# A change to a kernel

A Trainium2 kernel in raw Bass. Each change is traced through the code before it is run; then its result is given, and at the end why.

## The inputs

From the reference program:

~~~python
D_MODEL = 1024
BATCH = 1
SEQ = 256
DEPTH = 2
DEC_BATCH = 8
DEC_SEQ = 1
PAST_LEN = 2048
PAGE_SIZE = 128
D_MIX = D_MODEL
D_CONV = D_MIX // 2
D_LRU = D_MIX - D_CONV
N_LRU_HEADS = 8
LRU_HEAD_DIM = D_LRU // N_LRU_HEADS
SHORT_CONV_W = 3
LRU_CONV_W = 4
LRU_C = 8.0
D_IN = 3 * D_CONV + 2 * D_LRU
N_MEM = 256
N_MEM_HEADS = 4
MEM_HEAD_DIM = D_MODEL // N_MEM_HEADS
D_FF = 2816
N_EXPERTS = 8
TOP_K = 2
D_FF_EXPERT = 1408
N_DENSE = (DEPTH + 1) // 2
N_MOE = DEPTH // 2
EPS = 1e-6
kernel_name = 'hybrid_shortconv_rglru_xattn_moe_step'
~~~

The reference program's inputs, by name, type and shape:

~~~text
x_prompt: float32 [1, 256, 1024]
x_sample: float32 [8, 1, 1024]
state_shortconv: float32 [2, 8, 2, 512]
state_lru_conv: float32 [2, 8, 3, 512]
state_lru_h: float32 [2, 8, 512]
cache_mem_k: float32 [2, 8, 256, 4, 256]
cache_mem_v: float32 [2, 8, 256, 4, 256]
mem_prompt: float32 [1, 256, 1024]
norm_mix: float32 [2, 1024]
w_in: float32 [2, 1024, 2560]
w_short_conv: float32 [2, 3, 512]
w_lru_conv: float32 [2, 4, 512]
b_lru_conv: float32 [2, 512]
w_lru_a: float32 [2, 8, 64, 64]
b_lru_a: float32 [2, 512]
w_lru_x: float32 [2, 8, 64, 64]
b_lru_x: float32 [2, 512]
lru_lambda: float32 [2, 512]
norm_conv_out: float32 [2, 512]
norm_lru_out: float32 [2, 512]
w_mix_out: float32 [2, 1024, 1024]
norm_xattn: float32 [2, 1024]
norm_mem: float32 [2, 1024]
w_q: float32 [2, 1024, 1024]
w_k: float32 [2, 1024, 1024]
w_v: float32 [2, 1024, 1024]
w_o: float32 [2, 1024, 1024]
norm_ffn: float32 [2, 1024]
w_ff_gate: float32 [1, 1024, 2816]
w_ff_up: float32 [1, 1024, 2816]
w_ff_down: float32 [1, 2816, 1024]
w_router: float32 [1, 1024, 8]
w_moe_gate: float32 [1, 8, 1024, 1408]
w_moe_up: float32 [1, 8, 1024, 1408]
w_moe_down: float32 [1, 8, 1408, 1024]
norm_final: float32 [1024]
~~~

## The kernel

This version passes the check below. Parts that the changes do not touch are left out, as marked.

~~~python
import concourse.bass as bass
from concourse import mybir
from contextlib import ExitStack
import numpy as np
D = 1024
KT = D // 128
SEQ, DEC = 256, 8
T = SEQ + DEC
DEPTH = 2
G = 4
NZ = 20
MEM = 256
# ... lines 13 to 15 left out
E, FE = 8, 1408
FET = FE // 128
EPS = 1e-6
AREA = 20392
RAWS = 4
CW = 3072
DNW = 2816
DW = 2048
# ... lines 24 to 29 stand in the diff
SEL = 128 + 2 * 8 + 2
K_OF = ((0, 1, 2, 3), (1, 2, 3))
IN_AT, V_AT, K_AT, MIX_AT, Q_AT, O_AT = (0, 61), (10, 71), (14, 75), (18, 78), (22, 82), (26, 86)
K_NEXT, GU0, DOWN0, DOWN_END, MOE0 = 30, 31, 53, 61, 90
def places(l):
# ... lines 35 to 40 left out
UPW, DNQ = FE // 4, D // 4
# ... lines 42 to 50 left out
def moe_width(u):
    return moe_rows(u)[1] * (D if moe_phase(u)[0] == "down" else FE)
# ... lines 53 to 60 left out
_w = dict(g_mix=8, g_x=8, g_mem=8, g_ffn=8, g_fin=8, w_sc=12, w_lc=16, b_lc=4, b_a=4, b_x=4, lam=4,
          g_co=4, g_lo=4, st_sc=64, st_lc=96, st_h=32)
PK = {}
# ... lines 64 to 70 left out
def build(nc, x_in, mem_in, pk_in, dense_in, gu_in, down_in, moe_in, lru_in, router_in, cache_in,
# ... lines 72 to 76 left out
    with ctx:
        def sb(name, shape, dt=f32):
            return ctx.enter_context(nc.sbuf_tensor(name, shape, dt))
        def sem(name):
            return ctx.enter_context(nc.semaphore(name))
        raw = sb("raw", [128, RAWS, CW])
        whi = [sb(f"whi{i}", [128, HW], f32r) for i in range(4)]
        whi_at = nc.sbuf_base - 16 * HW
        wlo = [sb(f"wlo{i}", [128, HW], f32r) for i in range(4)]
        wlo_at = nc.sbuf_base - 16 * HW
        wcache = [nc.alloc_sbuf_tensor_at(f"wcache{i}{j}", [128, DW], f32, offset=o + 4 * DW * i)
                  for i in range(3) for j, o in enumerate((whi_at, wlo_at))]
        wide = [nc.alloc_sbuf_tensor_at(f"wide{i}", [128, CW], f32, offset=o + 4 * CW * i)
                for i in range(2) for o in (whi_at, wlo_at)]
        x = sb("x", [128, KT, T])
        a_hi = sb("a_hi", [128, KT, T], f32r)
        a_lo = sb("a_lo", [128, KT, T], f32r)
        pk = sb("pk", [128, DEPTH, NPK])
# ... lines 95 to 100 stand in the diff
        spt = sb("spt", [128, 4, DEPTH, G])
        rt = sb("rt", [128, T])
        rstd = sb("rstd", [128, T])
        stat = sb("stat", [128, 64])
        rcol = sb("rcol", [128, 4])
        area = sb("area", [128, AREA])
        probe = nc.sbuf_base
        base = probe - AREA * 4
        def at(name, offset, shape, dt=f32):
# ... lines 110 to 120 left out
        kts = [at(f"kt{i}", o, [128, KT, MEM]) for i, o in enumerate((24576, 16384))]
        vt = at("vt", 32768, [128, MT, D])
        z = at("z", 40960, [128, NZ, T])
        sq = at("sq", 40960, [128, KT, T])
        xc, rg, ig, av = (at(nm, 62080 + 4224 * i, [128, G, T]) for i, nm in enumerate(("xc", "rg", "ig", "av")))
        th = at("th", 40960, [128, G, T])
        hs = at("hs", 45184, [128, G, T])
        hf = at("hf", 71040, [128, KT, T])
# ... lines 129 to 136 left out
        o_s = at("o_s", 75008, [128, D])
# ... lines 138 to 145 left out
        ht = at("ht", 0, [128, 2, 2, D], f32r)
        hts = at("hts", 16384, [128, D], f32r)
# ... lines 148 to 151 left out
        oht = at("oht", 41984, [128, 2, 2, T], f32r)
# ... lines 153 to 156 left out
        sq_f = at("sq_f", 54592, [128, KT, T])
# ... lines 158 to 192 left out
        ps = ctx.enter_context(nc.psum_tensor("ps", [128, 8, 512], f32))
        raw_full = [sem(f"raw_full{i}") for i in range(RAWS)]
        spare_full = [sem(f"spare_full{i}") for i in range(2)]
        tail_full = [sem(f"cache_in_tails{i}") for i in range(2)]
        w_full = [sem(f"cache_in_w{i}") for i in range(6)]
        hi_done, lo_done, pe_done, evac = sem("hi_done"), sem("lo_done"), sem("pe_done"), sem("evac")
        s_mem = [sem(f"mem_in{i}") for i in range(2)]
        s_x = [sem(f"x_in{i}") for i in range(4)]
        s_first, s_gain = sem("first_half_in"), sem("first_params_in")
        s_par, s_lruw, s_small, s_kv, s_y, s_rw = (sem(n) for n in (
            "params_in", "lru_w_in", "small_out", "kv_out", "y_out", "router_in"))
        x_h, x_l, m_h, m_l, rm_done, rc_mm, rc_cp, gate_s = (sem(n) for n in (
            "stage_in_hi", "stage_in_lo", "mem_hi", "mem_lo", "mem_rstd", "mem_rstd_col_mm", "mem_rstd_col",
            "gate_scaled"))
        consts, dve_c = sem("consts"), sem("dve_chain")
        n_sq, n_ss, n_rt, n_h, n_hi, n_lo = (sem(n) for n in (
            "norm_squares", "norm_sum", "norm_root", "norm_scaled", "norm_hi", "norm_lo"))
        xc_done, gates_mm, gates_act, gate_a, u_w, u_sq = (sem(n) for n in (
            "xc_done", "gates_mm", "gates_act", "lru_a_done", "lru_w_done", "lru_root"))
        gelu_done, sm_done, lruw_zero = sem("gelu_done"), sem("small_ready"), sem("lru_w_zero")
        sc_mm, sc_max, sc_exp, sc_nrm, pt_mm, pt_cp, ov_mm, at_hi, at_lo = (sem(n) for n in (
            "score_mm", "score_max", "score_exp", "probs_ready", "probs_t_mm", "probs_t_ready", "attn_mm",
            "attn_hi", "attn_lo"))
        qm_ready, ss_max, ss_exp, ss_nrm, st_mm, st_cp, so_cp, sot_mm = (sem(n) for n in (
            "qm_ready", "s_score_max", "s_score_exp", "s_probs_ready", "s_probs_t_mm", "s_probs_t_ready",
            "s_attn_copied", "s_attn_t_mm"))
        so_half = sem("s_attn_first_heads")
        comb_ready, sp_ready = sem("combine_weights"), sem("softplus_ready")
        n_fold, pool_c, iu_done, sc_done = (sem(n) for n in (
            "norm_squares_folded", "pool_chain", "lru_gated_input", "short_conv_done"))
        cache_used, zeros, cx_done = sem("cache_used"), sem("masks_zeroed"), sem("short_conv_input")
        silu_done, ff_h = sem("silu_done"), sem("ff_h_ready")
        tk_mm, tk_cp, wr_ready, lg_mm, lg_cp, lt_mm, rk_in, rk_mm, route = (sem(n) for n in (
            "tok_major_mm", "tok_major_copied", "router_split", "logits_mm", "logits_copied", "logits_t_mm",
            "rank_in", "rank_mm", "routed"))
        g_in, g_exp, sp_in, sp_exp, ya_done, gs_cp = (sem(n) for n in (
            "gate_diff", "gate_exp", "softplus_in", "softplus_exp", "ya_ready", "slot_gate_ready"))
        oh_ready, ga_mm, ga_cp, oht_mm, oht_cp, small_mm, small_cp = (sem(n) for n in (
            "onehot_ready", "gather_mm", "gather_copied", "onehot_t_mm", "onehot_t_ready", "first_small_mm",
            "first_small_copied"))
        xs_cp, tok_ss, tok_rt, sel_id = (sem(n) for n in (
# ... lines 234 to 239 stand in the diff
        y_t, y_h, y_l, scat_mm, scat_add = (sem(n) for n in (
            "moe_y_moved", "moe_y_hi", "moe_y_lo", "scatter_mm", "scatter_added"))
        class Chain:
            def __init__(self, eng, s):
                self.eng, self.sem, self.n, self.off = eng, s, 0, 0
            def __call__(self, ins):
                ins.then_inc(self.sem, 1)
                self.n += 1
            def wait(self):
                self.eng.wait_ge(self.sem, self.n + self.off)
        SQUARED = ["mix0", "mem", "co0", "lo0", "xattn0", "ffn0", "mix1", "co1", "lo1", "xattn1", "ffn1", "fin"]
        NORMS = [name for name in SQUARED if name != "ffn1"]
        order = {name: i for i, name in enumerate(NORMS)}
        FOLDED = ["mix0", "mem", "co0", "lo0", "xattn0", "ffn0", "mix1", "co1", "lo1", "xattn1", "ffn1"]
        def y_part(buf, e, q):
            return buf[:, 4 * e + q, 0:DQ]
        def moe_slot(j):
            return raw[:, (MOE0 + j) % RAWS] if j < RAWS else wide[j - RAWS][:]
# ... lines 258 to 264 stand in the diff
            return ps[:, 0:2, :].rearrange("p a (k c) -> p (a k) c", c=128)[:, :, 4 * g:4 * g + 100:33]
        block = ctx.enter_context(nc.Block())
        SPLITS = ["g0", "g1", "fin"]
        STAGES = ["mix0", "xattn0", "ffn0", "mix1", "xattn1", "ffn1"]
        GAIN = dict(mix="g_mix", xattn="g_x", ffn="g_ffn")
# ... lines 270 to 274 left out
        def over_pair(row):
            w = row.shape[-1]
            return row[:].unsqueeze(1).to_broadcast([128, 2, w])
# ... lines 278 to 288 left out
        def _(sp):
# ... lines 290 to 326 left out
            for l in range(DEPTH):
# ... lines 328 to 337 left out
                for i, c in enumerate((4, 5, 2, 3)):
# ... lines 339 to 383 left out
            for j in range(4):
                sp.wait_ge(n_h, nh_of("fin", 2 * j + 2))
                sp.dma_start(y_out[:, 2 * j:2 * j + 2], hf[:, 2 * j:2 * j + 2]).then_inc(s_y, 16)
            sp.wait_ge(s_y, 64)
        @block.gpsimd
        def _(pool):
# ... lines 390 to 405 left out
                fold_chain(pool.tensor_tensor(buf[:, 0:2], buf[:, 0:2], buf[:, 2:4], ALU.add))
                fold_chain.wait()
                pool.tensor_tensor(buf[:, 0], buf[:, 0], buf[:, 1], ALU.add).then_inc(n_fold, 1)
            pool.memset(ones[:], 1.0).then_inc(consts, 1)
# ... lines 410 to 415 stand in the diff
            for l in range(DEPTH):
                IN, V, KX, MIX, Q, O = places(l)
                if l:
                    pool.wait_ge(pe_done, 2 * IN)
                pool.memset(lru_w[:], 0.0).then_inc(lruw_zero, 1)
                pool.wait_ge(lruw_zero, l + 1)
                for m in range(2):
                    for half in range(2):
                        q = slice(64 * half, 64 * half + 64)
# ... lines 425 to 466 left out
                if l:
                    for j in range(4):
# ... lines 469 to 475 left out
                        elif j == 1:
# ... lines 477 to 480 left out
            for j in range(2):
                pool.wait_ge(n_sq, sq_of("fin", j + 1))
                fold_chain(pool.tensor_tensor(sq_f[:, 2 * j], sq_f[:, 2 * j], sq_f[:, 2 * j + 1], ALU.add))
            fold_chain.wait()
            pool.tensor_tensor(sq_f[:, 0], sq_f[:, 0], sq_f[:, 2], ALU.add).then_inc(fin_fold, 1)
        @block.scalar
        def _(act):
# ... lines 488 to 505 left out
            def load_table(function, c=0):
                act.activation(warm[:, c:c + 1], epsb[:], function)
            def square(dst, src):
                act.activation(dst, src, ACT.Square).then_inc(n_sq, 1)
# ... lines 510 to 516 stand in the diff
                    act.activation(dst[:, k:k + 2], src(k), ACT.Copy).then_inc(n_hi, 1)
            def stage_hi(name, dst, k):
                act.activation(dst[:, k], x[:, k], ACT.Copy, scale=stage_gain(name, k)).then_inc(x_h, 1)
            def mem_hi(l, ks):
                for k in ks:
                    c = PK["g_mem"] + k
                    act.activation(m_hi[:, k], memn[:, k], ACT.Copy, scale=pk[:, l, c:c + 1]).then_inc(m_h, 1)
# ... lines 524 to 528 left out
            def attn_hi(l, h):
                act.wait_ge(ov_mm, HEADS * l + h + 1)
                act.activation(a_hi[:, HT * h:HT * h + 2, 0:SEQ], ps[:, 2 + h % 2, :].rearrange(
                    "p (a t) -> p a t", a=2), ACT.Copy).then_inc(at_hi, 1)
            act.wait_ge(consts, 4)
            load_table(ACT.Sqrt)
# ... lines 535 to 537 left out
            for j in range(4):
                act.wait_ge(s_x[j], 16)
                for k in (2 * j, 2 * j + 1):
                    stage_hi("mix0", a_hi, k)
# ... lines 542 to 553 left out
            for l in range(DEPTH):
                IN, V, KX, MIX, Q, O = places(l)
                P = pk[:, l, :]
                root(f"mix{l}", 1.0 / D)
# ... lines 558 to 563 left out
                def mem_root():
                    softplus_exp()
                    act.wait_ge(evac, IN + 1)
                    root("mem", 1.0 / D)
# ... lines 568 to 570 left out
                def sigmoids(t0):
                    def body():
                        for t in (t0, t0 + 1):
                            act.wait_ge(gates_mm, G * l + t + 1)
                            act.activation(rg[:, t], ps[:, 4 + 2 * (t % 2), 0:T], ACT.Sigmoid,
                                           bias=P[:, PK["b_a"] + t:PK["b_a"] + t + 1]).then_inc(gates_act, 1)
                            act.activation(ig[:, t], ps[:, 5 + 2 * (t % 2), 0:T], ACT.Sigmoid,
                                           bias=P[:, PK["b_x"] + t:PK["b_x"] + t + 1]).then_inc(gates_act, 1)
                    return body
                def decay():
                    act.wait_ge(gates_act, 2 * G * (l + 1))
                    act.wait_ge(sp_ready, 2)
                    for t in range(G):
                        act.activation(av[:, t], rg[:, t], ACT.Exp, scale=nsp[:, l, 0, t:t + 1])
                        act.activation(th[:, t], rg[:, t], ACT.Tanh, scale=nsp[:, l, 1, t:t + 1]).then_inc(gate_a, 1)
                    act.wait_ge(gate_a, G * (l + 1))
                    act.activation(rg[:], av[:], ACT.Square).then_inc(a_sq, 1)
                def lru_conv_base():
                    act.wait_ge(evac, IN + 2)
                    for t in range(G):
                        act.activation(xc[:, t], z[:, ZL + t], ACT.Identity,
                                       bias=P[:, PK["b_lc"] + t:PK["b_lc"] + t + 1],
                                       scale=P[:, PK["w_lc"] + 12 + t:PK["w_lc"] + 13 + t]).then_inc(conv_base, 1)
                def short_conv_base():
                    act.wait_ge(cx_done, l + 1)
                    for t in range(G):
                        act.activation(z[:, ZX + t], z[:, ZC + t], ACT.Copy,
                                       scale=P[:, PK["w_sc"] + 8 + t:PK["w_sc"] + 9 + t]).then_inc(conv_base, 1)
                def lru_root():
                    act.wait_ge(u_w, 2 * l + 1)
                    act.activation(th[:], th[:], ACT.Sqrt).then_inc(u_sq, 1)
                def gelu():
                    act.wait_ge(evac, IN + 8)
                    act.activation(z[:, ZG:ZG + G], z[:, ZG:ZG + G], ACT.Gelu_apprx_tanh).then_inc(gelu_done, 1)
                    load_table(ACT.Sqrt)
                def softplus_exp():
                    act.wait_ge(sp_in, 1)
                    act.activation(spt[:, 1], spt[:, 0], ACT.Exp, scale=-1.0).then_inc(sp_exp, 1)
# ... lines 609 to 612 left out
                for j, body in ((1, lru_conv_base), (6, short_conv_base)):
                    do[j] = lambda parts=(do.get(j), body): [fn() for fn in parts if fn]
                for j in range(10):
                    step(0, IN + j, do.get(j), split=l or j)
                def valued(j, body=None):
                    def run():
# ... lines 619 to 622 left out
                        for t in range(MT):
                            ins = act.activation(vt[:, t, j * 256:j * 256 + 256], ps[:, 2 * (k % 2) + t, 0:256],
                                                 ACT.Copy, scale=rcol[:, 2 * t:2 * t + 1])
# ... lines 626 to 661 left out
                def exps(h):
                    act.wait_ge(sc_max, HEADS * l + h + 1)
                    for t in range(2):
                        act.activation(pr[h % 2][:, t], ps[:, 4 + h % 2, t * MEM:(t + 1) * MEM], ACT.Exp,
                                       bias=stat[:, 2 * h + t:2 * h + t + 1],
# ... lines 667 to 681 left out
                for g in range(2):
                    act.activation(a_hi[:, :, SEQ + 4 * g:SEQ + 4 * g + 4], sample_out(g), ACT.Copy).then_inc(at_hi, 1)
# ... lines 684 to 696 left out
                def token_major(j):
                    c = slice(256 * j, 256 * j + 256)
# ... lines 699 to 705 left out
                if l:
# ... lines 707 to 711 left out
                    act.activation(rtk[:, 0:2], ps[:, 0, 0:4].rearrange("p (t c) -> p t c", c=2)[:, :, 0], ACT.Sqrt,
                                   bias=epsb[:, 0:1], scale=1.0 / D).then_inc(tok_rt, 1)
                    act.activation(rtk[0:DEC, 2:3], ps[0:DEC, 0, 4:5], ACT.Sqrt, bias=epsb[0:DEC, 0:1],
                                   scale=1.0 / D).then_inc(tok_rt, 1)
                    load_table(ACT.Exp, 1)
                    token_major(3)
                if l == 0:
# ... lines 719 to 727 left out
                    for k in range(KT):
                        stage_hi("ffn0", a_hi, k)
                    step(0, K_NEXT, lambda: root("ffn0", 1.0 / D))
# ... lines 731 to 740 left out
                    load_table(ACT.Sqrt)
                    def down_done(j):
                        def body():
                            act.wait_ge(evac, DOWN0 + j + 1)
                            stage_hi("mix1", a_hi, j)
# ... lines 746 to 750 left out
            def gathered(n, groups, w):
                for g in groups:
                    act.wait_ge(ga_mm, n * 4 + (g + 1))
                    act.activation(xg[:, 2 * g:2 * g + 2, 0:w], ps[:, gather_bank(g), 0:2 * SLOTS].rearrange(
                        "p (a c) -> p a c", a=2)[:, :, 0:w], ACT.Copy).then_inc(ga_cp, 1)
# ... lines 756 to 761 left out
            with act.Fori(0, rounds) as r:
                for p in range(4):
                    it = r * 4 + p
                    def gate(e):
                        act.wait_ge(moe_used, it * PAIR_CHUNKS + (8 * e + 4))
                        if e == 0:
                            act.wait_ge(gs_cp, it + 1)
                            for a in range(GRP):
                                act.activation(sgm[:, a], ps[:, a, 0:UPW], ACT.Silu,
                                               scale=strip_vs[:, p % 2, a, 1:2]).then_inc(m_silu, 1)
                        else:
                            for a in range(HALF):
                                act.activation(sgm[:, a], ps[:, a, 0:UPW], ACT.Silu,
                                               scale=slot_vs[:, p % 2, 1, 1:2]).then_inc(m_silu, 1)
# ... lines 776 to 780 left out
                    def y_hi():
                        act.wait_ge(moe_used, it * PAIR_CHUNKS + 20)
                        b = y_banks(0)[0]
                        act.activation(a_hi[0:CAPS[0], 0:3, 0:DNQ],
                                       ps[0:CAPS[0], b:b + 2, :].rearrange("p b (q c) -> p (b q) c", c=DNQ)[:, 0:3],
                                       ACT.Copy, scale=slot_vs[0:CAPS[0], p % 2, 0, 0:1]).then_inc(y_h, 1)
                    def y_hi_moved():
                        act.wait_ge(y_t, it + 1)
                        act.activation(a_hi[0:CAPS[0], 3, 0:DNQ], yt[0:CAPS[0]], ACT.Copy).then_inc(y_h, 1)
                    def y_hi_halves():
                        act.wait_ge(moe_used, it * PAIR_CHUNKS + 24)
                        b = y_banks(1)[0]
                        for h in range(HALF):
                            q = slice(64 * h, 64 * h + 64)
                            act.activation(a_hi[q, 4 + 2 * h:6 + 2 * h, 0:DNQ],
                                           ps[q, b, :].rearrange("p (q c) -> p q c", c=DNQ), ACT.Copy,
                                           scale=slot_vs[q, p % 2, 1, 0:1]).then_inc(y_h, 1)
# ... lines 798 to 814 left out
            load_table(ACT.Sqrt)
            for j in range(2):
                act.wait_ge(scat_add, rounds * 32 + (2 * j + 2))
                square(sq_f[:, 2 * j:2 * j + 2], x[:, 2 * j:2 * j + 2])
# ... lines 819 to 825 stand in the diff
        @block.vector
        def _(dve):
            chain = Chain(dve, dve_c)
            def col(l, name, i):
                c = PK[name] + i
                return pk[:, l, c:c + 1]
# ... lines 832 to 854 left out
            def root_reciprocal(name, w=T):
                dve.wait_ge(n_rt, order[name] + 1)
                chain.wait()
                chain(dve.reciprocal(rstd[:, 0:w], rt[:, 0:w]))
                chain.wait()
# ... lines 860 to 869 left out
            def mem_lo(l, ks):
                for k in ks:
                    dve.wait_ge(m_h, KT * l + k + 1)
                    dve.scalar_tensor_tensor(out=m_lo[:, k], in0=memn[:, k], scalar=col(l, "g_mem", k),
# ... lines 874 to 878 left out
            stage_lo("mix0", a_hi, a_lo, range(KT))
# ... lines 880 to 886 left out
            def softplus():
# ... lines 888 to 890 left out
                chain(dve.reciprocal(spt[:, 3], spt[:, 2]))
# ... lines 892 to 909 left out
                for i, c in enumerate((-8.0, 8.0)):
                    dve.tensor_scalar(nsp[:, :, i, :], spt[:, 2], c, None, ALU.mult).then_inc(sp_ready, 1)
            def keys(l, j, k):
                return dve.tensor_tensor(kts[l][:, 2 * j:2 * j + 2], banks(k, MEM), over_pair(rstm), ALU.mult)
            for l in range(DEPTH):
# ... lines 915 to 918 left out
                root_reciprocal(f"mix{l}")
# ... lines 920 to 922 left out
                def conv_tap(dst, src, name, state, taps, tap):
                    chain.wait()
                    s = taps - 1 - tap
                    for t in range(G):
                        w = col(l, name, 4 * tap + t)
# ... lines 928 to 960 left out
                def mem_rstd():
                    dve.wait_ge(n_rt, order["mem"] + 1)
                    dve.reciprocal(rstm[:], rt[:, 0:MEM]).then_inc(rm_done, 1)
# ... lines 964 to 982 left out
                def group_norm(name, src, gain):
                    root_reciprocal(name)
                    for k in range(G):
                        dve.scalar_tensor_tensor(out=src[:, k], in0=src[:, k], scalar=col(l, gain, k), in1=rstd[:],
                                                 op0=ALU.mult, op1=ALU.mult).then_inc(n_h, 1)
# ... lines 988 to 1058 left out
                def attn_lo(h):
                    dve.wait_ge(at_hi, 6 * l + h + 1)
                    dve.tensor_tensor(a_lo[:, HT * h:HT * h + 2, 0:SEQ],
                                      ps[:, 2 + h % 2, :].rearrange("p (a t) -> p a t", a=2),
                                      a_hi[:, HT * h:HT * h + 2, 0:SEQ].bitcast(f32), ALU.subtract).then_inc(at_lo, 1)
# ... lines 1064 to 1105 left out
                dve.tensor_tensor(a_lo[:, 6:8, 0:SEQ], ps[:, 3, :].rearrange("p (a t) -> p a t", a=2),
                                  a_hi[:, 6:8, 0:SEQ].bitcast(f32), ALU.subtract).then_inc(at_lo, 1)
# ... lines 1108 to 1141 left out
                if l == 0:
# ... lines 1143 to 1146 left out
                    def gated(off, j, last=False):
                        k = GU0 + j
                        dve.wait_ge(pe_done, off * 2 + (2 * k + 1))
                        dve.tensor_tensor(sg[k % 2][:], ps[:, 2 * (k % 2), 0:T], rstd[:], ALU.mult).then_inc(gate_s, 1)
# ... lines 1151 to 1206 left out
            dve.scalar_tensor_tensor(
                out=oh[:, :, 0:CAPS[0]], in0=iot[:, 0:CAPS[0]].unsqueeze(1).to_broadcast([128, 3, CAPS[0]]), scalar=1.0,
                in1=rk_e[:, :, 0:1].to_broadcast([128, 3, CAPS[0]]), op0=ALU.add, op1=ALU.is_equal).then_inc(oh_ready, 1)
# ... lines 1210 to 1266 left out
            chain(dve.tensor_tensor(m2[:], m2[:], gt[:, :, 2:3].to_broadcast([128, 3, E]), ALU.mult))
# ... lines 1268 to 1274 left out
            for w, i in ((128, slice(0, 2)), (DEC, slice(2, 3))):
# ... lines 1276 to 1279 left out
            for w, i in ((128, slice(0, 2)), (DEC, slice(2, 3))):
# ... lines 1281 to 1292 left out
            def slot_values(n, pair, banks):
                slot_v, strip_v, turned_in = slot_vs[:, pair % 2], strip_vs[:, pair % 2], oht[:, pair % 2]
                dve.wait_ge(oht_mm, n + 1)
                for u, w in ((0, CAPS[0]), (1, 2 * CAPS[1])):
                    got = ps[0:w, banks[u], 0:3 * SEL].rearrange("p (i c) -> p i c", c=SEL)
                    both = got[:, :, 128:128 + 2 * E].rearrange("p i (h c) -> p i h c", c=E)
                    dve.tensor_reduce(slot_v[0:w, u, 0:1], both[:, :, :, 2 * pair + u:2 * pair + u + 1], AX.XYZ, ALU.add)
# ... lines 1300 to 1302 left out
                dve.tensor_copy(strip_v[0:CAPS[0]], slot_v[0:CAPS[0], 0].unsqueeze(1).to_broadcast([CAPS[0], GRP, 2]))
# ... lines 1304 to 1306 left out
                for u, w in ((0, CAPS[0]), (1, 2 * CAPS[1])):
                    got = ps[0:w, banks[u], 0:3 * SEL].rearrange("p (i c) -> p i c", c=SEL)
                    dve.tensor_copy(turned_in[0:w, u, 0:SEQ].rearrange("p (i c) -> p i c", c=128), got[:, 0:2, 0:128])
                    ins = dve.tensor_copy(turned_in[0:w, u, SEQ:T], got[:, 2, 0:DEC])
                ins.then_inc(oht_cp, 2)
            rounds = dve.value_load(cnt_i[0:1, 0:1], min_val=1, max_val=3)
            with dve.Fori(0, rounds) as r:
                for p in range(4):
                    it = r * 4 + p
                    def hidden(e):
# ... lines 1317 to 1328 left out
                        else:
                            for a in range(HALF):
                                dve.wait_ge(m_silu, it * (GRP + HALF) + (GRP + a + 1))
                                for h in range(HALF):
                                    q, c = slice(64 * h, 64 * h + 64), UPW * (2 * h + a)
# ... lines 1334 to 1346 left out
                    def y_out():
# ... lines 1348 to 1352 left out
                        dve.scalar_tensor_tensor(
                            out=a_lo[0:96, 0:3, 0:DNQ],
                            in0=ps[0:96, b:b + 2, :].rearrange("p b (q c) -> p (b q) c", c=DNQ)[:, 0:3],
                            scalar=slot_v[0:96, 0, 0:1], in1=a_hi[0:96, 0:3, 0:DNQ].bitcast(f32),
                            op0=ALU.mult, op1=ALU.subtract).then_inc(y_l, 1)
                        y_move(2).then_inc(y_t, 1)
                        dve.wait_ge(y_h, it * 4 + 2)
                        dve.tensor_tensor(a_lo[0:96, 3, 0:DNQ], yt[0:96], a_hi[0:96, 3, 0:DNQ].bitcast(f32),
                                          ALU.subtract).then_inc(y_l, 1)
                    def y_out_halves():
                        b = y_banks(1)[0]
                        for h in range(HALF):
                            q, o = slice(64 * h, 64 * h + 64), slice(64 - 64 * h, 128 - 64 * h)
                            dve.wait_ge(y_h, it * 4 + (3 + h))
                            dve.scalar_tensor_tensor(
                                out=a_hi[o, 4 + 2 * h:6 + 2 * h, 0:DNQ],
                                in0=ps[q, b, :].rearrange("p (q c) -> p q c", c=DNQ), scalar=slot_v[q, 1, 0:1],
                                in1=a_hi[q, 4 + 2 * h:6 + 2 * h, 0:DNQ].bitcast(f32),
                                op0=ALU.mult, op1=ALU.subtract).then_inc(y_l, 1)
                    def scattered(it, last):
                        for f in range(KT):
                            dve.wait_ge(scat_mm, it * 8 + (f + 1))
                            dve.tensor_tensor(x[:, f], x[:, f], ps[:, scatter_bank(f, last), 0:T], ALU.add)\
# ... lines 1376 to 1386 left out
                    if p < 3:
                        slot_values(it + 1, p + 1, (6, 7))
                    hidden(1)
                    hidden_out(1)
# ... lines 1391 to 1403 stand in the diff
                pe.matmul(out, w_hi, m_hi_, start=first, stop=False)
                pe.matmul(out, w_hi, m_lo_, start=False, stop=False)
                return pe.matmul(out, w_lo, m_hi_, start=False, stop=last)
            def chunk(off, k, body):
# ... lines 1408 to 1445 left out
            def values(k, s):
                h = (2 * k + s) % 4
                for t in range(MT):
                    for i in range(4 * s, 4 * s + 4):
                        m = slice(t * 128, t * 128 + 128)
                        w = slice((i - 4 * s) * 256, (i - 4 * s) * 256 + 256)
# ... lines 1452 to 1463 left out
            def first_sum():
                pe.wait_ge(n_fold, 1)
                pe.matmul(ps[:, 4, 0:T], ones[:], sq_x[:, 0], start=True, stop=False)
                pe.wait_ge(n_sq, sq_of("mix0", 4))
                for i in (6, 7):
                    last = pe.matmul(ps[:, 4, 0:T], ones[:], sq_x[:, i], start=False, stop=i == KT - 1)
                last.then_inc(n_ss, 1)
            def folded_sum(name, src, w=T):
                pe.wait_ge(n_fold, FOLDED.index(name) + 1)
                pe.wait_ge(n_rt, order[name])
                pe.matmul(ps[:, 4, 0:w], ones[:], src[:, 0], start=True, stop=True).then_inc(n_ss, 1)
# ... lines 1475 to 1485 left out
            def token_major(j):
                pe.wait_ge(x_l, stage_of("ffn1", 2 * j + 2))
                if j == 0:
                    pe.wait_ge(n_rt, order["xattn1"] + 1)
                elif j < 3:
                    pe.wait_ge(tk_cp, 3 * j)
                b = token_banks(j)
                for t in range(2):
                    c = slice(128 * t, 128 * t + 128)
                    for part, src in enumerate((xb_hi, xb_lo)):
                        for a in range(2):
                            last = pe.transpose(ps[:, b[t], 256 * part + 128 * a:256 * part + 128 * a + 128],
# ... lines 1498 to 1507 left out
            for l in range(DEPTH):
                IN, V, KX, MIX, Q, O = places(l)
                kt = kts[l]
                by_a = proj(a_hi, a_lo, T)
# ... lines 1512 to 1525 left out
                if l:
                    first_chunk(IN, stage_in("mix1"), a_hi, a_lo, T)
# ... lines 1528 to 1546 left out
                def first_gates():
                    pe.wait_ge(s_lruw, 64 * (l + 1))
                    pe.wait_ge(xc_done, l + 1)
                    pe.wait_ge(n_rt, order["mix1" if l else "mem"] + 1)
# ... lines 1551 to 1626 left out
                def sample_outputs(b0):
                    vals = [cached(DEC + b0 + u) for u in range(4)]
                    for h in range(HEADS):
                        for m in range(MT):
                            for u in range(4):
# ... lines 1632 to 1634 left out
                                last = pe.matmul(ps[g:g + 32, h // 2, (h % 2) * 256:(h % 2) * 256 + 256],
                                                 ptm[:, m, h, b, :], vals[u](o),
                                                 start=b < 4 and m == 0 and h % 2 == 0, stop=b >= 4 and m == MT - 1,
                                                 skip_group_check=True)
# ... lines 1639 to 1671 left out
                first_chunk(O, lambda p: pe.wait_ge(at_lo, 6 * l + (5 if p < 3 else 6)), a_hi, a_lo, T)
# ... lines 1673 to 1678 left out
                if l == 0:
# ... lines 1680 to 1682 left out
                    first_chunk(GU0, stage_in("ffn0"), a_hi, a_lo, T)
# ... lines 1684 to 1688 left out
            for i in range(3):
                pe.matmul(ps[:, 2, 0:128], ident[:], ones[:], start=True, stop=True)
# ... lines 1691 to 1698 left out
            for i, (c0, w) in enumerate(TT):
                last = pe.matmul(ps[0:w, 0, 2 * i:2 * i + 2], sq[:, 0, c0:c0 + w], ones[:, 0:2], start=True, stop=True)
# ... lines 1701 to 1710 left out
            def gather_group(g, w=CAPS[0]):
                for a in range(2):
                    f = slice((2 * g + a) * 128, (2 * g + a) * 128 + 128)
                    out = ps[:, gather_bank(g), a * SLOTS:a * SLOTS + w]
                    for part in range(2):
                        for i in range(2):
                            pe.matmul(out, ht[:, i, part, f], oh[:, i, 0:w], start=i == 0 and part == 0, stop=False)
                    last = pe.matmul(out, hts[:, f], oh[:, 2, 0:w], start=False, stop=True)
                last.then_inc(ga_mm, 1)
            def gather_small():
                w, c = CAPS[1], SLOT0[1]
                for k in range(KT):
                    f = slice(k * 128, k * 128 + 128)
                    out = ps[:, 7, k * w:k * w + w]
                    for part in range(2):
                        for i in range(2):
                            pe.matmul(out, ht[:, i, part, f], oh[:, i, c:c + w], start=i == 0 and part == 0, stop=False)
                    last = pe.matmul(out, hts[:, f], oh[:, 2, c:c + w], start=False, stop=True)
                last.then_inc(small_mm, 1)
            def slots(banks):
                for u, w in ((0, CAPS[0]), (1, 2 * CAPS[1])):
                    for i in range(3):
                        last = pe.matmul(ps[0:w, banks[u], i * SEL:i * SEL + SEL],
                                         oh[:, i, SLOT0[u]:SLOT0[u] + w], sel[:, i], start=i == 0, stop=i == 2,
                                         skip_group_check=True)
# ... lines 1736 to 1741 left out
            with pe.Fori(0, rounds) as r:
                for p in range(4):
                    it = r * 4 + p
                    def moe_chunk(u):
                        kind, e, j = moe_phase(u)
                        if u == 0 and p:
                            pe.wait_ge(y_l, r * 16 + (4 * p - 2))
                        if u < 4:
                            pe.wait_ge(ga_cp, it * 4 + (u + 1))
                        elif u == 4:
                            pe.wait_ge(oht_cp, it * 2 + 2)
                            pe.wait_ge(scat_add, it * 8 + 8)
                        elif u == 8:
# ... lines 1755 to 1757 left out
                        elif u == 12:
                            pe.wait_ge(hm_done, it * 2 + 1)
                            pe.wait_ge(hx_cp, it * 6 + 3)
                        elif u == 16:
                            pe.wait_ge(m_silu, it * (GRP + HALF) + (GRP + HALF))
                        elif u == 20:
# ... lines 1764 to 1770 left out
                        span, n, depth = (D, DNQ, FET) if kind == "down" else (FE, UPW, KT)
                        for i in range(count):
                            k = k0 + i
                            for a in range((GRP, HALF)[e]):
                                for g in range(4):
# ... lines 1776 to 1780 left out
                                    q = slice(32 * g, 32 * g + 32)
                                    if kind == "down":
                                        out = ps[q, y_banks(e)[a // 2], n * (a % 2):n * (a % 2) + n]
                                        tokens = hx[e][:, k, t:t + 32]
                                    else:
                                        out = ps[q, a + (GRP if kind == "up" else 0), 0:n]
                                        tokens = xg[:, k, SLOT0[e] + t:SLOT0[e] + t + 32]
                                    last = pe.matmul(out, tokens, w[:, c:c + n],
                                                     start=k == 0 and (kind != "down" or a != 1), stop=k == depth - 1,
                                                     skip_group_check=True)
                        last.then_inc(moe_used, 1)
                    def turn(e):
                        pe.wait_ge(hm_done, it * 2 + (e + 1))
                        pe.wait_ge(oht_cp, it * 2 + (2 if e == 0 or p == 3 else 4))
                        for t0, t1, b in ((0, 5, 6), (5, 10, 7), (10, 11, 5)):
                            for f in range(t0, t1):
                                w = CAPS[0]
# ... lines 1798 to 1824 stand in the diff
                            gather_group(1)
                            pe.wait_ge(tk_cp, 12)
                        moe_chunk(u)
                        if p == 0 and u < 2:
                            gather_group(u + 2)
# ... lines 1830 to 1835 left out
                        if p and u == 1:
                            scatter(r * 4 + (p - 1), p - 1)
# ... lines 1838 to 1843 left out
                            turn(1)
                        if u == 20 and p < 3:
                            for g in range(4):
                                gather_group(g, SLOTS)
# ... lines 1848 to 1862 stand in the diff
    a = {k: np.asarray(v) for k, v in inputs.items()}
    c = np.ascontiguousarray
    def rows(w, k):
        return w.reshape(*w.shape[:-2], k, 128, w.shape[-1]).swapaxes(-3, -2)
# ... lines 1867 to 1898 left out
    for u in (*range(8), *range(16, 20)):
        k0, count = moe_rows(u)
        part = mats[moe_chunk_of(u) // 4][:, :, k0:k0 + count]
        moe[:, moe_chunk_of(u), :, 0:moe_width(u)] = part.reshape(E, 128, moe_width(u))
# ... lines 1903 to 1906 left out
    vc = a["cache_mem_v"].reshape(DEPTH, DEC, MT, 128, D).transpose(0, 1, 3, 2, 4).reshape(DEPTH, DEC, 128, DW)
    ins = dict(x_in=x_in, mem_in=mem_in, pk_in=np.stack(packs, axis=1), dense_in=np.concatenate(layers), gu_in=gu,
               down_in=down, moe_in=moe, lru_in=lru, router_in=router, cache_in=np.concatenate([kc, vc], axis=1))
    outs = dict(y_out=(128, KT, T), k_out=(DEPTH, 128, KT, MEM), v_out=(DEPTH, 128, MT, D),
# ... lines 1911 to 1917 left out
    y = r["y_out"].transpose(1, 0, 2).reshape(D, T).T
# ... lines 1919 to 1921 left out
    def part(name, n):
        return s[:, OC[name]:OC[name] + n]
    return (c(y[None, 0:SEQ]), c(y[SEQ:T, None]), c(part("p_sc", 2)[:, None]), c(part("p_lc", 3)[:, None]),
            c(part("p_h", 1)), c(k_mem), c(v_mem),
            c(part("s_sc", 16).reshape(DEPTH, 2, DEC, 512).swapaxes(1, 2)),
            c(part("s_lc", 24).reshape(DEPTH, 3, DEC, 512).swapaxes(1, 2)), c(part("s_h", 8)))
~~~

## The check

Each version is built for the chip and then run in the instruction-level simulator with its race detector on. The run must end, and the outputs must be finite and agree with the reference within bounds. A version can fail by a data race, a semaphore race, a deadlock, NaN or inf, wrong values, a read of memory that it has not written, or a refusal by the build. The simulator fills memory that was never written with NaN and refuses most reads of bytes that still belong to an earlier tile.

## Change 1, to the kernel above

~~~diff
--- before.py
+++ after.py
@@ -24,6 +24,7 @@
 DQ = 256
 TT = ((0, 128), (128, 128), (256, 8))
 PAIR_CHUNKS = 24
+QT = T // 4
 CACHES = 16
 WARM = 12
 HW = 1536
@@ -95,6 +96,7 @@
         ones = sb("ones", [128, 128])
         ident = sb("ident", [128, 128])
         epsb = sb("epsb", [128, 1])
+        share = sb("share", [128, 128])
         warm = sb("warm", [128, 2])
         sml = sb("sml", [128, G, NOC])
         nsp = sb("nsp", [128, DEPTH, 2, G])
@@ -234,6 +236,8 @@
             "ffn_in_samples", "token_sums", "token_roots", "slot_select_ident"))
         conv_base, a_sq = sem("conv_base"), sem("lru_a_squared")
         fin_g, gs_sum, fin_fold = sem("final_gain"), sem("slot_sums"), sem("final_squares_folded")
+        shared = sem("share_matrix")
+        fin_r, fin_spread = sem("final_root_inverse"), sem("final_root_spread")
         moe_full = [sem(f"moe_chunk_in{i}") for i in range(MOE_SLOTS)]
         moe_used, m_silu, hm_done, hx_mm, hx_cp = (sem(n) for n in (
             "moe_chunk_used", "moe_silu", "moe_hidden", "moe_ht_mm", "moe_ht_copied"))
@@ -258,7 +262,7 @@
         def y_banks(e):
             return (0, 1) if e == 0 else (3, 4)
         def scatter_bank(f, last):
-            return (0, 1, 5, 6)[f % 4] if last else 3 + f % 4
+            return (0, 1, 2, 5, 6, 7, 4, 3)[f] if last else 3 + f % 4
         def gather_bank(g):
             return (2, 5, 6, 7)[g]
         def sample_out(g):
@@ -410,6 +414,7 @@
             pool.memset(ident[:], 0.0).then_inc(consts, 1)
             pool.memset(epsb[:], EPS).then_inc(consts, 1)
             pool.wait_ge(consts, 3)
+            pool.memset(share[:], 1.0 / 32).then_inc(shared, 1)
             pool.affine_select(out=ident[:], in_=ident[:], compare_op=ALU.not_equal, fill=1.0, base=0,
                                pattern=[[-1, 128]], channel_multiplier=1).then_inc(consts, 1)
             fold("mix0", sq_x, 2)
@@ -510,7 +515,7 @@
             def root(name, scale):
                 w = MEM if name == "mem" else T
                 act.wait_ge(n_ss, order[name] + 1)
-                act.activation(rt[:, 0:w], ps[:, 2 if name == "fin" else 4, 0:w], ACT.Sqrt, bias=epsb[:, 0:1], scale=scale).then_inc(n_rt, 1)
+                act.activation(rt[:, 0:w], ps[:, 4, 0:w], ACT.Sqrt, bias=epsb[:, 0:1], scale=scale).then_inc(n_rt, 1)
             def norm_hi(name, src, dst, ks=range(0, KT, 2)):
                 for k in ks:
                     act.wait_ge(n_h, nh_of(name, k + 2))
@@ -819,7 +824,8 @@
             for k in range(4, KT):
                 act.wait_ge(scat_add, rounds * 32 + (k + 1))
                 square(sq_f[:, k], x[:, k])
-            root("fin", 1.0 / D)
+            act.wait_ge(n_ss, order["fin"] + 1)
+            act.activation(rt[:, 0:QT], ps[:, 0, 0:QT], ACT.Sqrt, bias=epsb[:, 0:1], scale=1.0 / D).then_inc(n_rt, 1)
             for k in range(4, KT):
                 c = PK["g_fin"] + k
                 act.activation(hf[:, k], x[:, k], ACT.Copy, scale=pk[:, 0, c:c + 1]).then_inc(fin_g, 1)
@@ -1391,13 +1397,18 @@
                     y_out()
                     y_out_halves()
                 scattered(r * 4 + 3, True)
-            root_reciprocal("fin")
+            dve.wait_ge(n_rt, order["fin"] + 1)
+            dve.reciprocal(rstd[:, 0:QT], rt[:, 0:QT]).then_inc(fin_r, 1)
+            dve.wait_ge(fin_spread, 1)
             for k in range(4):
-                dve.scalar_tensor_tensor(out=hf[:, k], in0=x[:, k], scalar=col(0, "g_fin", k), in1=rstd[:],
-                                         op0=ALU.mult, op1=ALU.mult).then_inc(n_h, 1)
+                dve.scalar_tensor_tensor(out=hf[:, k].rearrange("p (g c) -> p g c", c=QT),
+                                         in0=x[:, k].rearrange("p (g c) -> p g c", c=QT), scalar=col(0, "g_fin", k),
+                                         in1=ps[:, 4:8, 0:QT], op0=ALU.mult, op1=ALU.mult).then_inc(n_h, 1)
             for k in (4, 6):
                 dve.wait_ge(fin_g, k - 2)
-                dve.tensor_tensor(hf[:, k:k + 2], hf[:, k:k + 2], over_pair(rstd), ALU.mult).then_inc(n_h, 2)
+                both = hf[:, k:k + 2].rearrange("p k (g c) -> p k g c", c=QT)
+                dve.tensor_tensor(both, both, ps[:, 4:8, 0:QT].unsqueeze(1).to_broadcast([128, 2, 4, QT]),
+                                  ALU.mult).then_inc(n_h, 2)
         @block.tensor
         def _(pe):
             def mm3(out, w_hi, w_lo, m_hi_, m_lo_, first, last):
@@ -1798,27 +1809,37 @@
                                 last = pe.transpose(ps[:, b, (f - t0) * w:(f - t0) * w + w],
                                                     hm[0:w, f * 128:f * 128 + 128], ident[0:w, 0:w])
                             last.then_inc(hx_mm, 1)
+                    def scatter_large(f, bank, turned_in):
+                        w = slice((f % 2) * 128, (f % 2) * 128 + 128)
+                        for j, part in enumerate((a_hi, a_lo)):
+                            pe.matmul(ps[:, bank, 0:T], y_part(part, 0, f // 2)[0:96, w], turned_in[0:96, 0], start=j == 0,
+                                      stop=False)
+                    def scatter_small(f, bank, turned_in):
+                        w = slice((f % 2) * 128, (f % 2) * 128 + 128)
+                        pe.matmul(ps[:, bank, 0:T], y_part(a_hi, 1, f // 2)[:, w], turned_in[:, 1], start=False,
+                                  stop=True).then_inc(scat_mm, 1)
                     def scatter(it, p):
-                        last_pair = p == 3
-                        turned_in = oht[:, p % 2]
-                        if not last_pair:
-                            pe.wait_ge(ga_cp, it * 4 + 7)
-                            pe.wait_ge(y_l, it * 4 + 4)
+                        pe.wait_ge(ga_cp, it * 4 + 7)
+                        pe.wait_ge(y_l, it * 4 + 4)
                         for f in range(KT):
-                            if last_pair and f == 0:
-                                pe.wait_ge(y_l, it * 4 + 2)
                             if f >= 4:
                                 pe.wait_ge(scat_add, it * 8 + (f + 5))
-                            w = slice((f % 2) * 128, (f % 2) * 128 + 128)
-                            parts = [(y_part(a_hi, 0, f // 2)[0:96, w], turned_in[0:96, 0]),
-                                     (y_part(a_lo, 0, f // 2)[0:96, w], turned_in[0:96, 0]),
-                                     (y_part(a_hi, 1, f // 2)[:, w], turned_in[:, 1])]
-                            for j, (y, tokens) in enumerate(parts):
-                                if last_pair and j == 2 and f in (0, 4):
-                                    pe.wait_ge(y_l, it * 4 + (3 + f // 4))
-                                last = pe.matmul(ps[:, scatter_bank(f, last_pair), 0:T], y, tokens, start=j == 0,
-                                                 stop=j == 2)
-                            last.then_inc(scat_mm, 1)
+                            scatter_large(f, scatter_bank(f, False), oht[:, p % 2])
+                            scatter_small(f, scatter_bank(f, False), oht[:, p % 2])
+                    def scatter_end(it, p):
+                        pe.wait_ge(y_l, it * 4 + 2)
+                        for f in range(7):
+                            if f == 2:
+                                pe.wait_ge(ga_cp, it * 4 + 5)
+                            scatter_large(f, scatter_bank(f, True), oht[:, p % 2])
+                        for f in range(KT):
+                            if f == 0:
+                                pe.wait_ge(y_l, it * 4 + 3)
+                            elif f == 4:
+                                pe.wait_ge(y_l, it * 4 + 4)
+                            elif f == 7:
+                                scatter_large(f, scatter_bank(f, True), oht[:, p % 2])
+                            scatter_small(f, scatter_bank(f, True), oht[:, p % 2])
                     for u in range(PAIR_CHUNKS):
                         if p == 0 and u == 0:
                             pe.wait_ge(scat_add, it * 8 + 8)
@@ -1848,15 +1869,23 @@
                         if u == 20 and p == 3:
                             pe.wait_ge(oh_ready, it + 3)
                             gather_group(0)
-                scatter(r * 4 + 3, 3)
+                scatter_end(r * 4 + 3, 3)
             pe.wait_ge(n_rt, order["fin"])
-            for k in (4, 0, 5, 6, 7):
+            for k in (4, 5, 6, 7, 0):
                 if k:
                     pe.wait_ge(n_sq, sq_of("fin", k - 1))
                 else:
                     pe.wait_ge(fin_fold, 1)
-                last = pe.matmul(ps[:, 2, 0:T], ones[:], sq_f[:, k], start=k == 4, stop=k == KT - 1)
+                for g in range(4):
+                    last = pe.matmul(ps[32 * g:32 * g + 32, 0, 0:QT], ones[:, 0:32], sq_f[:, k, QT * g:QT * g + QT],
+                                     start=k == 4, stop=k == 0, skip_group_check=True)
             last.then_inc(n_ss, 1)
+            pe.wait_ge(shared, 1)
+            pe.wait_ge(fin_r, 1)
+            for g in range(4):
+                q = slice(32 * g, 32 * g + 32)
+                last = pe.matmul(ps[:, 4 + g, 0:QT], share[q], rstd[q, 0:QT], start=True, stop=True)
+            last.then_inc(fin_spread, 1)
 def kernel(**inputs):
     import concourse.bacc as bacc
     from concourse.bass_utils import run_bass_kernel_spmd as run
~~~

### Trace

1. Hunks in order.
- `QT = T // 4` gives 264 // 4 = 66, and 4·66 = 264.
- `share` is a new [128,128] fp32 buffer, 512 bytes per partition.
- New semaphores are `shared`, `fin_r` and `fin_spread`.
- `scatter_bank(f, True)` becomes (0,1,2,5,6,7,4,3)[f], one bank per f.
- Pool writes `share` with 1/32.
- `root` always reads bank 4. The final root is written out separately, on bank 0, 66 columns.
- DVE: the final reciprocal is 66 wide, and the products read `ps[:, 4:8, 0:QT]`.
- PE: `scatter` is split, and `scatter_end` serves the last pair.
- PE: the final sum uses four column strips in bank 0, then a spread into banks 4 to 7.

2. Is there room for `share`? In bytes per partition: raw 49152; whi and wlo 49152; x, a_hi and a_lo 25344. NPK from `_w` is 284, so pk is 2272. ones and ident take 1024, epsb 4, share 512, warm 8. NOC from the unpacked parts is 54, so sml is 864. nsp 64, spt 128, rt and rstd 2112, stat 256, rcol 16, area 81568. The sum is 212476, or 212544 with the three small buffers rounded to 32. The Trainium skill's SBUF page gives 224 KiB minus a 16 KiB carveout, or 212992. A few hundred bytes remain, so it fits narrowly. Three more semaphores bring the printed list to about 140 of the 256 on the core, of which some are reserved.

3. `share` on Pool: its memset sits between `pool.wait_ge(consts, 3)` and the affine_select on `ident`. It touches neither `ident` nor the `consts` count. PE reads it only after `pe.wait_ge(shared, 1)`.

4. `scatter` for p < 3. Waits `ga_cp it*4+7`, `y_l it*4+4` and `scat_add it*8+(f+5)` remain. The three matmuls per f keep their order: start on a_hi large, then a_lo large, then the small one with stop and `scat_mm`. Nothing changes in effect.

5. `scatter_end`, operands. `y_l` rises 4 per pair: two in `y_out`, two in `y_out_halves`. At it = 3 the large part waits for 14, which covers both a_lo writes and, through DVE's wait on `y_h`, the a_hi writes. Small parts f = 0..3 read a_hi slots 4 and 5, written at h = 0 (wait 15). f = 4..7 read slots 6 and 7 (wait 16). The `elif` chain reaches f == 7 after f == 4 has already waited, so all eight operands are covered.

6. `scatter_end`, banks 0, 1, 3 and 4. Banks 0 and 1 held the large y; the `y_l` wait of 4it+2 follows the ACT and DVE reads shown. Small y uses `y_banks(1)[a // 2]` with a < 2, so only bank 3. Large matmuls for f = 0..6 avoid bank 3, and f = 7 enters it after y_l 4it+4, when both halves have been read by ACT and DVE. Bank 4 last held the small expert's up product, read by `hidden(1)`; `turn(1)` waited for `hm_done it*2+2`.

7. Banks 5, 6 and 7 held `turn(1)`'s transposes. Their evacuation must precede the small down chunks, which consume `hx`; the u == 20 wait is left out. Those chunks come before `scatter_end` on PE, and their operands are those copies. Bank 7 is newly used, but `turn(1)` fills it for f = 5..9 just like its neighbours.

8. Bank 2 is new. At u == 20, p == 3, `gather_group(0)` fills bank 2 for the next pair. Could scatter f = 2 overwrite it before ACT copies? `pe.wait_ge(ga_cp, it * 4 + 5)` is exactly n = it+1, g = 0, at f == 2. Could that wait never be met? It needs ACT's `gathered(it + 1, (0,), ...)` inside the same round, the last round included. If ACT took that copy at the head of the next round, the last round would hang. The ACT call stands in left-out lines 798 to 814 or 756 to 761. PE primes group 0 one pair ahead and puts only groups 1 to 3 at the next round's head, which is consistent with a tail copy. This remains unproved.

9. Open accumulation groups. Seven groups are open at once, each in its own bank. Under the Trainium skill's PSUM page a first_mm clears bits only in its own bank and written quadrants, so no partial sum is lost. No bank is reused, so the dropped `scat_add` waits for f ≥ 4 are not needed. DVE takes `scat_mm` in order f = 0..7 with the same bank tuple.

10. Next round: p == 0, u == 0 waits `scat_add it*8+8`. With the initial 8, that is every earlier add, so all eight banks are read before reuse.

11. Final sum. k = 4 waits for its square, which needs `scat_add rounds*32+5`; bank 0 (f = 0) was read by then. Per strip: out [32,66] at partitions 32g, lhsT [128,32], rhs [128,66]. start at k = 4 clears quadrant g of bank 0, four disjoint quadrants, and k = 0 ends with stop. k = 0 waits for `fin_fold`. Meanwhile DVE may read banks 6, 7, 4 and 3, never 0. The last matmul raises `n_ss`, and matmuls complete in order. ACT then reads 128 written partitions × 66 columns.

12. Reciprocal. DVE waits for `n_rt`, writes `rstd[:, 0:66]` and raises `fin_r`. The lost `chain.wait()` guarded DVE's own earlier chained work. The x values read next are covered by scat_add → squares → n_ss → n_rt. DVE no longer reads `rstd` itself, and PE reads it after `fin_r`.

13. Spread. lhsT `share[q]` is [32,128] and rhs `rstd[q, 0:66]` is [32,66], both starting at 32g, K = 32. The sum is 32·(1/32)·r = r on all 128 partitions for token 66g+c. Do concurrent row tiles collide? Each writes its own bank 4+g. Those banks' last DVE reads (f = 6, 3, 4, 5) precede square 7, which the sum waited for. Start partition 96 is legal for a row tile on the TensorE page.

14. Products. `hf[:, k]` and `x[:, k]` view as [128,4,66], matching `ps[:, 4:8, 0:66]`; only one tensor input is in PSUM. The pair form is [128,2,4,66] with a zero-step dimension, three free dims after the partition. `n_h` still gains 4 + 2 + 2 = 8, so the stores' waits are met. `fin_spread` orders DVE after all four matmuls, and ACT touches no PSUM afterwards.

15. Weighing: no fault follows from the printed lines. The riskiest access is scatter f = 2 into bank 2, closed against overwriting by `pe.wait_ge(ga_cp, it * 4 + 5)`; a hang in the last round is possible only if the unseen ACT copy comes later. The narrow SBUF margin is second. The forecast is that the version passes.

Verdict before the run: it passes the check (chance of passing: 80 in 100).

### Result

The version passed the check.

## Why change 1 passed

A near version failed with a data race:

~~~text
PsumBankConflict: PSUM bank conflict (core 0): PE WRITE(ps) and the earlier PE WRITE(ps) both use PSUM bank 1, partitions 0-31, and nothing orders them: the earlier instruction is PE instruction #7543 and engine PE is only synchronized with PE instructions through #7542. PSUM collision: two Tensor Engine matmuls from different row tiles (stationary operands at SBUF partitions 0 and 32, tiling mode 32x128) write the same PSUM bank quadrant (partitions 0-127 and 0-127) without ordering. The PE array runs different row tiles of one tiling mode concurrently; on trn2 this is NRT error 1004 (PSUM_COLLISION) at 4 or more fp32 columns per matmul and silently wrong sums at 1-2 columns.
[cut]
~~~

From that version to this one:

~~~diff
--- before.py
+++ after.py
@@ -1402,9 +1402,11 @@
             dve.wait_ge(fin_spread, 1)
             for k in range(4):
-                dve.scalar_tensor_tensor(out=hf[:, k], in0=x[:, k], scalar=col(0, "g_fin", k), in1=ps[:, 1, 0:T],
-                                         op0=ALU.mult, op1=ALU.mult).then_inc(n_h, 1)
+                dve.scalar_tensor_tensor(out=hf[:, k].rearrange("p (g c) -> p g c", c=QT),
+                                         in0=x[:, k].rearrange("p (g c) -> p g c", c=QT), scalar=col(0, "g_fin", k),
+                                         in1=ps[:, 4:8, 0:QT], op0=ALU.mult, op1=ALU.mult).then_inc(n_h, 1)
             for k in (4, 6):
                 dve.wait_ge(fin_g, k - 2)
-                dve.tensor_tensor(hf[:, k:k + 2], hf[:, k:k + 2], ps[:, 1, 0:T].unsqueeze(1).to_broadcast([128, 2, T]),
+                both = hf[:, k:k + 2].rearrange("p k (g c) -> p k g c", c=QT)
+                dve.tensor_tensor(both, both, ps[:, 4:8, 0:QT].unsqueeze(1).to_broadcast([128, 2, 4, QT]),
                                   ALU.mult).then_inc(n_h, 2)
         @block.tensor
@@ -1883,5 +1885,5 @@
             for g in range(4):
                 q = slice(32 * g, 32 * g + 32)
-                last = pe.matmul(ps[:, 1, QT * g:QT * g + QT], share[q], rstd[q, 0:QT], start=True, stop=True)
+                last = pe.matmul(ps[:, 4 + g, 0:QT], share[q], rstd[q, 0:QT], start=True, stop=True)
             last.then_inc(fin_spread, 1)
 def kernel(**inputs):
~~~

The easiest place to break was the spread of the inverse root. Its four matmuls use `share[q]` with `q` starting at partitions 0, 32, 64 and 96, so they are four row tiles. Nothing on PE orders one against the next, and each output spans all 128 partitions.

The passing line is `last = pe.matmul(ps[:, 4 + g, 0:QT], share[q], rstd[q, 0:QT], ...)`: bank 4, 5, 6 or 7 for each tile. The near version wrote `ps[:, 1, QT * g:QT * g + QT]`. Its columns were disjoint (0–65, 66–131 and so on), yet all were in bank 1. The message names that pair: bank 1, stationary operands at SBUF partitions 0 and 32. The deciding rule is in the message, and the Trainium skill's PSUM page agrees: different row tiles may not write one bank and quadrant at the same time, whichever columns they use. DVE follows with `ps[:, 4:8, 0:QT]` in both products.

The sum before it may share bank 0, because its strips take all 128 rows and write disjoint quadrants through `ps[32 * g:32 * g + 32, 0, 0:QT]`; the same page allows column tiles that. Banks 4 to 7 are free by then: their last adds (f = 6, 3, 4, 5) precede the square of k = 7, which the sum waits for.

On a chip. No chip run of this version is shown, and a pass in the simulator leaves that open.

The trace in hindsight. The forecast was right. Step 13 decided it: "Each writes its own bank 4+g", which is exactly where the near version differs.

Step 11 is false in "Meanwhile DVE may read banks 6, 7, 4 and 3". The sum starts after the square of k = 4, which waits for `rounds * 32 + 5`, so f = 4 in bank 6 is already added. Banks 7, 4 and 3 remain. Bank 0 is free either way.

The SBUF sum recounts to 212476 bytes, and the pass confirms that `share` fits. Steps 7, 8 and 10 rested in part on left-out lines: the wait at u == 20, ACT's tail copy of group 0, and the initial 8 in `scat_add`. The pass shows no hang or conflict there in the simulated run; which round counts that run covers is not shown.

To carry over. When one matmul is split into several with stationary operands at different start partitions (32-row tiles), check that tiles not ordered against each other write different PSUM banks wherever their output quadrants overlap; disjoint columns of one bank do not suffice.
